# A change to a kernel

A Trainium2 kernel in Tile. Each change is traced through the code before it is run; then its result is given, and at the end why.

## The inputs

From the reference program:

~~~python
D_MODEL = 1024
BATCH = 1
SEQ = 256
DEPTH = 1
EPS = 1e-6
NEG_INF = -1e30
FORCE_SCORE = 1e9
ROPE_THETA = 500000.0
Q_BLOCK = 128
A_HEADS = 8
A_KV_HEADS = 2
A_HEAD_DIM = 64
A_ROPE_DIM = A_HEAD_DIM // 4
CMP_LEN = 32
CMP_STRIDE = 16
CMP_HIDDEN = 256
SLC_LEN = 64
SLC_TOPK = 16
WINDOW = 512
A_WIDTH = A_HEADS * A_HEAD_DIM
A_KV_WIDTH = A_KV_HEADS * A_HEAD_DIM
B_HEADS = 8
Q_LORA = 256
KV_LORA = 128
B_NOPE = 64
B_ROPE = 32
B_V = 64
B_QK = B_NOPE + B_ROPE
B_WIDTH = B_HEADS * B_V
MIX_WIDTH = A_WIDTH + B_WIDTH
IN_SIZES = (A_WIDTH, A_KV_WIDTH, A_KV_WIDTH, A_KV_WIDTH, A_KV_WIDTH, A_KV_WIDTH, A_KV_WIDTH,
            3 * A_HEADS, Q_LORA, KV_LORA, B_ROPE)
IN_WIDTH = sum(IN_SIZES)
P_HEADS = 8
N_KEYS = 128
N_EXPERTS = N_KEYS * N_KEYS
P_KEY_DIM = 256
P_TOPK = 16
P_CHUNK = 128
kernel_name = 'hybrid_nsa_mla_peer_layer'
~~~

The reference program's inputs, by name, type and shape:

~~~text
x: float32 [1, 256, 1024]
positions: int32 [1, 256]
norm1_gain: float32 [1, 1024]
w_in: float32 [1, 1024, 1720]
nsa_q_gain: float32 [1, 64]
nsa_kc_gain: float32 [1, 64]
nsa_ks_gain: float32 [1, 64]
nsa_kw_gain: float32 [1, 64]
cmp_pos: float32 [1, 32, 64]
cmp_k_w1: float32 [1, 2048, 256]
cmp_k_w2: float32 [1, 256, 64]
cmp_v_w1: float32 [1, 2048, 256]
cmp_v_w2: float32 [1, 256, 64]
mla_q_lora_gain: float32 [1, 256]
mla_w_uq: float32 [1, 256, 768]
mla_kv_lora_gain: float32 [1, 128]
mla_w_ukv: float32 [1, 128, 1024]
mla_q_gain: float32 [1, 96]
mla_k_gain: float32 [1, 96]
out_gain_a: float32 [1, 512]
out_gain_b: float32 [1, 512]
w_out: float32 [1, 1024, 1024]
norm2_gain: float32 [1, 1024]
peer_w_q: float32 [1, 1024, 2048]
peer_sub_keys: float32 [1, 8, 2, 128, 128]
peer_u: float32 [1, 16384, 1024]
peer_v: float32 [1, 16384, 1024]
~~~

## The kernel

This version passes the check below. Parts that the changes do not touch are left out, as marked.

~~~python
import numpy as np
import concourse.bacc as _bacc
import concourse.bass as bass
import concourse.tile as tile
from concourse import mybir
from concourse.bass_utils import run_bass_kernel_spmd
F32 = mybir.dt.float32
F32R = mybir.dt.float32r
F16 = mybir.dt.float16
BF16 = mybir.dt.bfloat16
I32 = mybir.dt.int32
U32 = mybir.dt.uint32
AF = mybir.ActivationFunctionType
ALU = mybir.AluOpType
AX = mybir.AxisListType
PSUM = bass.MemoryType.PSUM
EPS = 1e-6
NEG = -1e30
LOWEST = -3e38
ROPE_THETA = 500000.0
GSCALE = 32768.0
MAGIC = 12582912.0
TWO_PI = 6.283185307179586
PI_DOWN = 3.1415925025939941
C_ID = 0
C_SEL = 128
C_BLK = 256
C_CMN = 264
C_CM1 = 296
C_INV = 328
C_IOTA = 344
C_TRI = 472
C_I16 = 600
C_ONE = 616
C_N = 617
P_G1 = 0
P_G2 = 8
P_OG = 16
P_QL = 24
P_KVL = 26
P_POS = 27
P_N = 43
R_Q = 0
R_KS = 64
R_KW = 128
R_KC = 192
R_BQ = 256
R_BK = 352
R_N = 448
WIN_GROUPS = (256, 184, 256, 256, 256, 256, 256)
# ... lines 51 to 72 left out
def body(tc, nc, ap, dbg=None):
    V, A, T, G, S = nc.vector, nc.scalar, nc.tensor, nc.gpsimd, nc.sync
    def tap(name, src):
        if dbg and name in dbg:
            S.dma_start(out=ap["dbg_" + name], in_=src)
    from contextlib import ExitStack
    with ExitStack() as ctx:
        pool = lambda name, bufs, **k: ctx.enter_context(tc.tile_pool(name=name, bufs=bufs, **k))
# ... lines 81 to 86 left out
        big = tc.alloc_tile_pool(name="big", bufs=1)
        def slot(i, name, dt=F32):
            return big.tile([128, 4096], dt, tag="b%d" % i, name=name)
        class Ring:
            def __init__(self, ap, size, n):
                self.ap, self.size, self.n, self.i = ap, size, n, 0
            def __call__(self, w=None):
                o = (self.i % self.n) * self.size
                self.i += 1
                return self.ap[:, o:o + (w or self.size)]
        class Ring2:
            def __init__(self, aps):
                self.aps, self.i = aps, 0
            def __call__(self):
                self.i += 1
                return self.aps[(self.i - 1) % len(self.aps)]
        def bank(name, tag="ps"):
            return ps.tile([128, 512], F32, tag=tag, name=name, bufs=4 if tag == "ps" else 2)
        def accum(name):
            return acc.tile([128, 512], F32, tag="acc", name=name)
        nraw = [0]
        def raw(name, mixed=False):
            nraw[0] += 1
            t = "raw" if not mixed else ("raw", "lo", "lo", "raw", "lo", "raw", "lo")[nraw[0] % 7]
            return (rawp if t == "raw" else ring).tile([128, 1024], F32, tag=t, name=name)
        def small(shape, name, dt=F32, bufs=None):
            return sm.tile(shape, dt, tag=name, name=name, bufs=bufs or 2)
        def mm3(out, ahi, alo, bhi, blo, start, stop):
            T.matmul(out, lhsT=ahi, rhs=bhi, start=start, stop=False)
            T.matmul(out, lhsT=ahi, rhs=blo, start=False, stop=False)
            T.matmul(out, lhsT=alo, rhs=bhi, start=False, stop=stop)
        def rsqrt(out, ss, n, p=128, m=1):
            x = small([128, 16], "rs_x")[:p, :m]
            V.tensor_scalar(x, ss, 1.0 / n, EPS, op0=ALU.mult, op1=ALU.add)
            G.tensor_tensor(out, x, mhalf[:p, :m], op=ALU.pow)
        mhalf = cst.tile([128, 16], F32, name="mhalf")
        G.memset(mhalf, -0.5)
        fe = slot(0, "fe")
        r_tsf = Ring(fe[:, 0:1024], 512, 2)
        r_rt1 = Ring(fe[:, 1024:1536], 256, 2)
        r_rt2 = Ring(fe[:, 1536:2048], 256, 2)
        r_sq = Ring(fe[:, 2048:3072], 512, 2)
        r_pc = Ring(fe[:, 3072:3328], 128, 2)
        r_cqn = Ring(fe[:, 3328:4096], 384, 2)
        xx = slot(1, "xx")
        x = xx[:, 0:2048].rearrange("p (t d) -> p t d", t=2)
        xs1 = xx[:, 2048:4096]
        xs = xs1.rearrange("p (t d) -> p t d", t=2)
        con = cst.tile([128, C_N], F32, name="con")
        ident = con[:, C_ID:C_ID + 128]
        one = con[:, C_ONE:C_ONE + 1]
        pp = cst.tile([128, P_N], F32, name="pp")
        posi = cst.tile([128, 3], I32, name="posi")
        iot = cst.tile([128, 128, 4], F16, name="iot")
        posf = cst.tile([128, 3], F32, name="posf")
        xnT = cst.tile([128, 8, 2, 256], F32R, name="xnT", tag="xT")
        wsm = slot(5, "wsm")
        wuq = wsm[:, 0:1536].rearrange("p (k n) -> p k n", k=2)
        wukv = wsm[:, 1536:2560]
        r_P = Ring(wsm[:, 0:2560], 512, 5)
        w2 = wsm[:, 2560:2816].rearrange("p (a b n) -> p a b n", a=2, b=2)
        gA = wsm[:, 2816:3584].rearrange("p (h d) -> p h d", h=12)
        gB = wsm[:, 3584:3584 + 256]
        gKC, gBQ, gBK = gB[:, 0:64], gB[:, 64:160], gB[:, 160:256]
        cm = slot(6, "cm")
        kT2 = cm[:, 0:1024].rearrange("p (v g t) -> p v g t", v=2, g=2)
        VCb = cm[:, 0:512].rearrange("p (m d) -> p m d", m=8)
        blk = cm[:, 1024:3072].rearrange("p (v c g n) -> p v c g n", v=2, c=16, g=2)
        hg = cm[:, 3072:3328].rearrange("p (v f n) -> p v f n", v=2, f=2)
        kc = cm[:64, 3328:3392]
        vc = cm[:64, 3392:3456]
        Z = cm[:64, 3456:3584]
        kcT = cm[:, 3584:3648]
        rope = cm[:, 3648:3840].rearrange("p (a n) -> p a n", a=4)
        tri = cm[:, 3840:3968].bitcast(BF16).rearrange("p (a n) -> p a n", a=2)
        trim, idb = tri[:, 0, :], tri[:, 1, :]
        zer = cm[:, 3968:4096].bitcast(BF16)
        scrB = slot(7, "scrB")
        sqb = scrB[:, 0:768]
        qn = scrB[:, 768:1536].rearrange("p (h d) -> p h d", h=8)
        kn = scrB[:, 1536:2304].rearrange("p (h d) -> p h d", h=8)
        qas = [scrB[:, o:o + 768].rearrange("p (h d) -> p h d", h=12) for o in (2304, 0)]
        cqT = scrB[:, 3072:3584].rearrange("p (k t) -> p k t", k=2)
        ckvT = scrB[:, 3584:3840]
        misc = cst.tile([128, 120], F32, name="misc")
        gate = misc[:, 0:48].rearrange("p (t n) -> p t n", t=2)
        rkr = misc[:, 48:112].rearrange("p (t n) -> p t n", t=2)
        krss = misc[:, 112:114]
        ro = misc[:, 114:118].rearrange("p (t n) -> p t n", t=2)
        qkB = slot(4, "qkB")
        qTb = qkB[:, 0:2048].rearrange("p (h t) -> p h t", h=8)
        kTb = qkB[:, 2048:4096].rearrange("p (h t) -> p h t", h=8)
        qTa = xs1[:, 0:1024].rearrange("p (r t) -> p r t", r=4)
        kTa = xs1[:, 1024:1536].rearrange("p (b t) -> p b t", b=2)
        vA = xs1[:, 1536:2048].rearrange("p (t n) -> p t n", t=2)
        vB = ring.tile([128, 1024], F32, tag="hi", name="vB").rearrange("p (t n) -> p t n", t=2)
        PT = [ring.tile([128, 1024], F32, tag="hi", name="PT") for k in range(2)]
        r_PT = Ring2([t[:, q * 512:(q + 1) * 512] for t in PT for q in range(2)])
        tsls = [slice(tt * 128, (tt + 1) * 128) for tt in range(2)]
        offs = np.cumsum([0] + [8 * g for g in WIN_GROUPS])
        class Side:
            def __init__(self, depth):
                self.depth, self.todo, self.live, self.i = depth, [], [], 0
            def add(self, *units):
                self.todo += units
            def step(self, n=1):
                for _ in range(n):
                    if self.i >= len(self.live):
                        self.i = 0
                        if self.todo and len(self.live) < self.depth:
                            self.live.append(self.todo.pop(0))
                    if not self.live:
                        return
                    if next(self.live[self.i], "end") == "end":
                        self.live.pop(self.i)
                    else:
                        self.i += 1
            def has(self, u):
                return u in self.todo or u in self.live
            def drain(self):
                while self.todo or self.live:
                    self.step()
        def load_pack(src, w, name):
            r = [raw(name, True)[:, :4 * w] for q in range(2)]
            for q in range(2):
                S.dma_start(out=r[q], in_=src[:, q * 4 * w:(q + 1) * 4 * w])
            return r
        def split_pack(r, i, w, name):
            d = slot(i, name, F32R)
            hi, lo = d[:, :8 * w], d[:, 2048:2048 + 8 * w]
            out = (hi.rearrange("p (k n) -> p k n", k=8), lo.rearrange("p (k n) -> p k n", k=8))
            def half(q, e=None, lo_now=True, hi_now=True):
                cs = slice(q * 4 * w, (q + 1) * 4 * w)
                if hi_now:
                    A.activation(out=hi[:, cs], in_=r[q], func=AF.Copy)
                if not lo_now:
                    return
                if (e or (V, G)[q]) is V:
                    V.tensor_tensor(lo[:, cs], r[q], hi[:, cs].bitcast(F32), op=ALU.subtract)
                else:
                    for u in range(2):
                        us = slice(cs.start + u * 2 * w, cs.start + (u + 1) * 2 * w)
                        G.tensor_tensor(lo[:, us], r[q][:, u * 2 * w:(u + 1) * 2 * w], hi[:, us].bitcast(F32), op=ALU.subtract)
            return out, half
        def transposed_split(src, gain_col, dst, tt, ring_f):
            fs = []
            for kk in range(2):
                b = bank("tx")
                for k in range(4):
                    c = kk * 4 + k
                    T.transpose(b[:, k * 128:(k + 1) * 128], src[:, c * 128:(c + 1) * 128], ident)
                yield
                f = ring_f().rearrange("p (k n) -> p k n", k=4)
                fs.append(f)
                V.tensor_tensor(f, b.rearrange("p (k n) -> p k n", k=4),
                                pp[:, gain_col + kk * 4:gain_col + kk * 4 + 4, None].broadcast_to((128, 4, 128)), op=ALU.mult)
                A.activation(out=dst[:, kk * 4:kk * 4 + 4, 0, tt * 128:(tt + 1) * 128], in_=f, func=AF.Copy)
                yield
            for kk in range(2):
                V.tensor_tensor(dst[:, kk * 4:kk * 4 + 4, 1, tt * 128:(tt + 1) * 128], fs[kk],
                                dst[:, kk * 4:kk * 4 + 4, 0, tt * 128:(tt + 1) * 128].bitcast(F32), op=ALU.subtract)
        def mm_pack(o, tt, w, xT=xnT):
            hi, lo = w
            for n, (q, ww) in enumerate(((0, hi), (1, hi), (0, lo))):
                for k in range(8):
                    T.matmul(o, lhsT=xT[:, k, q, tsls[tt]], rhs=ww[:, k, :], start=(n == 0 and k == 0), stop=(n == 2 and k == 7))
                yield
        def all_of(*gens):
            for g in gens:
                yield from g
        def do(gen):
            for _ in gen:
                pass
        cosf, sinf, nsin = rope[:, 2, :], rope[:, 3, :], rope[:, 0, :]
        def rotate(X, H, half, col, step, p=128, dst=None):
            cv = cosf[:p, col * 16:(col + 1) * 16:step][:, None, None, :].broadcast_to((p, H, 2, half))
            sv = sinf[:p, col * 16:(col + 1) * 16:step][:, None, :].broadcast_to((p, H, half))
            nv = nsin[:p, col * 16:(col + 1) * 16:step][:, None, :].broadcast_to((p, H, half))
            t1 = r_rt1(H * 2 * half)[:p].rearrange("p (h a f) -> p h a f", h=H, a=2)
            t2 = r_rt2(H * 2 * half)[:p].rearrange("p (h a f) -> p h a f", h=H, a=2)
            Xv = X.rearrange("p h (a f) -> p h a f", a=2)
            D = Xv if dst is None else dst.rearrange("p h (a f) -> p h a f", a=2)
            V.tensor_tensor(t1, Xv, cv, op=ALU.mult)
            V.tensor_tensor(t2[:, :, 0, :], Xv[:, :, 1, :], nv, op=ALU.mult)
            V.tensor_tensor(t2[:, :, 1, :], Xv[:, :, 0, :], sv, op=ALU.mult)
            V.tensor_tensor(D, t1, t2, op=ALU.add)
        def rope_tables():
            ang, kf = rope[:, 0, :], rope[:, 1, :]
# ... lines 275 to 277 left out
            V.tensor_scalar(kf, ang, 1.0 / TWO_PI, None, op0=ALU.mult)
            V.tensor_scalar(kf, kf, MAGIC, None, op0=ALU.add)
            V.tensor_scalar(kf, kf, MAGIC, None, op0=ALU.subtract)
            c1 = 6.28125
            c2 = float(np.float32(round((TWO_PI - c1) * 2 ** 20) / 2 ** 20))
            c3 = float(np.float32(TWO_PI - c1 - c2))
            for c in (c1, c2, c3):
                V.scalar_tensor_tensor(ang, kf, -c, ang, op0=ALU.mult, op1=ALU.add)
            V.tensor_scalar(ang, ang, PI_DOWN, -PI_DOWN, op0=ALU.min, op1=ALU.max)
            A.activation(out=sinf, in_=ang, func=AF.Sin)
            V.scalar_tensor_tensor(kf, ang, -1.0, ang, op0=ALU.mult, op1=ALU.max)
            V.tensor_scalar(kf, kf, -1.0, TWO_PI / 4, op0=ALU.mult, op1=ALU.add)
            A.activation(out=cosf, in_=kf, func=AF.Sin)
            V.tensor_scalar(nsin, sinf, -1.0, None, op0=ALU.mult)
        def low_post(tt, b):
            sq = r_sq()
            ss = small([128, 2], "l_ss")
            A.activation(out=sq[:, 0:256], in_=b[:, 0:256], func=AF.Square, accum_out=ss[:, 0:1])
# ... lines 296 to 305 left out
            V.tensor_scalar(cqn[tt][:, 256:384], b[:, 256:384], rr[:, 1:2], None, op0=ALU.mult)
            V.tensor_scalar(gate[:, tt, :], gate[:, tt, :], 1.0, None, op0=ALU.add)
            V.reciprocal(gate[:, tt, :], gate[:, tt, :])
        kv6 = cm[:, 0:1024].rearrange("p (v g n c l) -> p v g n c l", v=2, g=2, n=16, c=8)
        def kv_T(w):
            b = bank("kvT")
            for v in range(2):
                for n, (q, ww) in enumerate(((0, w[0]), (1, w[0]), (0, w[1]))):
# ... lines 314 to 318 left out
            for g in range(2):
                A.activation(out=kT2[0:64, :, g, :], in_=bv[g * 64:(g + 1) * 64, :, :], func=AF.Copy)
                V.tensor_copy(kT2[64:128, :, g, 0:255], bv[g * 64:(g + 1) * 64, :, 1:256])
            yield
        def blocks():
            for v in range(2):
                for ch in range(2):
                    for g in range(2):
                        G.tensor_tensor(blk[:, v, ch * 8:ch * 8 + 8, g, 0:15],
                                        kv6[:, v, g, ch:ch + 15, :, 0].rearrange("p n c -> p c n"),
                                        pp[:, P_POS + ch * 8:P_POS + ch * 8 + 8, None].broadcast_to((128, 8, 15)), op=ALU.add)
                yield
        def b_T(tt):
            bt = bank("lowT")
            for k in range(3):
                T.transpose(bt[:, k * 128:(k + 1) * 128], cqn[tt][:, k * 128:(k + 1) * 128], ident)
            V.tensor_tensor(cqT[:, :, tsls[tt]], bt[:, 0:256].rearrange("p (k t) -> p k t", k=2),
                            pp[:, P_QL:P_QL + 2, None].broadcast_to((128, 2, 128)), op=ALU.mult)
            V.tensor_scalar(ckvT[:, tsls[tt]], bt[:, 256:384], pp[:, P_KVL:P_KVL + 1], None, op0=ALU.mult)
        def b_proj(tt):
            tsl = tsls[tt]
            ssq = small([128, 16], "b_ss")
            rb = small([128, 16], "b_rs")
            bk = bank("bk")
            T.matmul(bk, lhsT=ckvT[:, tsl], rhs=wukv[:, 0:512], start=True, stop=True)
            sqk = r_sq()
            A.activation(out=sqk, in_=bk, func=AF.Square)
            bq = []
            for i in range(2):
                b = bank("bq%d" % i)
                bq.append(b)
                for k in range(2):
                    T.matmul(b[:, :384], lhsT=cqT[:, k, tsl], rhs=wuq[:, k, i * 384:(i + 1) * 384], start=(k == 0), stop=(k == 1))
                A.activation(out=sqb[:, i * 384:(i + 1) * 384], in_=b[:, :384], func=AF.Square)
            V.tensor_reduce(out=ssq[:, 8:16], in_=sqk.rearrange("p (h d) -> p h d", h=8), axis=AX.X, op=ALU.add)
            V.tensor_scalar(ssq[:, 8:16], ssq[:, 8:16], krss[:, tt:tt + 1], None, op0=ALU.add)
            yield
            bvv = bank("bv")
            T.matmul(bvv, lhsT=ckvT[:, tsl], rhs=wukv[:, 512:1024], start=True, stop=True)
            A.activation(out=vB[:, tt, :], in_=bvv, func=AF.Copy)
            V.tensor_reduce(out=ssq[:, 0:8], in_=sqb.rearrange("p (h d) -> p h d", h=8), axis=AX.X, op=ALU.add)
            rsqrt(rb, ssq, 96.0, 128, 16)
            yield
# ... lines 362 to 370 left out
        def b_qkT(tt):
            for src, dst in ((kn, kTb), (qn, qTb)):
                for i in range(2):
                    bt = bank("bT")
                    for h in range(4):
                        T.transpose(bt[:96, h * 128:(h + 1) * 128], src[:, i * 4 + h, :], ident)
                    A.activation(out=dst[:96, i * 4:(i + 1) * 4, tsls[tt]], in_=bt[:96, :].rearrange("p (h t) -> p h t", h=4), func=AF.Copy)
                    yield
        def a_norm(tt, b, lo, hi):
            n = hi - lo
            qa = qas[tt][:, lo:hi, :]
            bv = b[:, :n * 64].rearrange("p (h d) -> p h d", h=n)
            ssq = small([128, 8], "a_ss")[:, :n]
            rb = small([128, 8], "a_rs")[:, :n]
            sq = r_sq()[:, :n * 64]
            A.activation(out=sq, in_=b[:, :n * 64], func=AF.Square)
            V.tensor_reduce(out=ssq, in_=sq.rearrange("p (h d) -> p h d", h=n), axis=AX.X, op=ALU.add)
            if n == 4:
                A.activation(out=vA[:, tt, :], in_=b[:, 256:512], func=AF.Copy)
            rsqrt(rb, ssq, 64.0, 128, n)
            yield
            V.tensor_tensor(qa, bv, rb[:, :, None].broadcast_to((128, n, 64)), op=ALU.mult)
            V.tensor_tensor(qa, qa, gA[:, lo:hi, :], op=ALU.mult)
            rotate(qa[:, :, 0:16], n, 8, tt, 2)
            yield
        def a_qT(tt):
            bt = bank("aT")
            for r in range(4):
                T.transpose(bt[:, r * 128:(r + 1) * 128], qas[tt][:, 2 * r:2 * r + 2, :], ident)
            A.activation(out=qTa[:, :, tsls[tt]], in_=bt.rearrange("p (r t) -> p r t", r=4), func=AF.Copy)
            yield
        def a_kT(tt):
            bt = bank("aT2")
            for r in range(2):
                T.transpose(bt[:, r * 128:(r + 1) * 128], qas[tt][:, 8 + 2 * r:10 + 2 * r, :], ident)
            A.activation(out=kTa[:, :, tsls[tt]], in_=bt[:, :256].rearrange("p (r t) -> p r t", r=2), func=AF.Copy)
            yield
        w1t = {}
        def load_w1():
            for v in range(2):
                for ch in range(4):
                    t = raw("w1", True)
                    S.dma_start(out=t, in_=ap["w1"][v][:, ch * 1024:(ch + 1) * 1024])
                    w1t[v, ch] = t.rearrange("p (c m) -> p c m", c=4)
        def hidden(v, bh):
            for half in range(2):
                o = bh[:, (v * 2 + half) * 64:(v * 2 + half + 1) * 64]
                for c in range(16):
                    T.matmul(o, lhsT=w1t[v, c // 4][:, c % 4, half * 128:(half + 1) * 128], rhs=blk[:, v, c, :, :], start=(c == 0), stop=(c == 15))
                    if c % 4 == 3:
                        yield
        def compress_out(bh):
            A.activation(out=hg, in_=bh[:, :256].rearrange("p (v f n) -> p v f n", v=2, f=2), func=AF.Gelu_apprx_tanh)
            yield
            b2 = bank("cmp2")
            for v in range(2):
                for half in range(2):
                    T.matmul(b2[:64, v * 64:(v + 1) * 64], lhsT=hg[:, v, half, :], rhs=w2[:, v, half, :], start=(half == 0), stop=(half == 1))
            ssc = small([64, 1], "c_ss")
            rsc = small([64, 1], "c_rs")
            A.activation(out=kc, in_=b2[:64, 0:64], func=AF.Square, accum_out=ssc)
            A.activation(out=vc, in_=b2[:64, 64:128], func=AF.Copy)
            rsqrt(rsc, ssc, 64.0, 64, 1)
            yield
            V.scalar_tensor_tensor(kc, b2[:64, 0:64], rsc, gKC[:64, :], op0=ALU.mult, op1=ALU.mult)
            rotate(kc[:, None, 0:16], 1, 8, 2, 2, p=64)
            for g in range(2):
                V.tensor_copy(Z[g * 32:(g + 1) * 32, g * 64:(g + 1) * 64], kc[g * 32:(g + 1) * 32, :])
            yield
            b3 = bank("kcT")
            T.transpose(b3[:, 0:64], Z, ident[:64, :64])
            T.matmul(b3[:, 64:128], lhsT=con[:64, C_SEL:C_SEL + 128], rhs=vc, start=True, stop=True)
            V.tensor_copy(kcT, b3[:, 0:64])
            V.tensor_tensor(VCb, b3[:, 64:128][:, None, :].broadcast_to((128, 8, 64)),
                            con[:, C_BLK:C_BLK + 8, None].broadcast_to((128, 8, 64)), op=ALU.mult)
            yield
        ev = [0]
        def evac(dst, src):
            ev[0] = (ev[0] + 1) % 3
            if ev[0] == 0:
                V.tensor_copy(dst, src)
            else:
                A.activation(out=dst, in_=src, func=AF.Copy)
        def finish(o, tt, ab):
            ov = o.rearrange("p (c t) -> p c t", c=4)
            s2 = r_sq().rearrange("p (c t) -> p c t", c=4)
            f = r_tsf().rearrange("p (c t) -> p c t", c=4)
            V.tensor_tensor(f, ov, pp[:, P_OG + ab * 4:P_OG + ab * 4 + 4, None].broadcast_to((128, 4, 128)), op=ALU.mult)
            h = mixT[:, ab * 4:ab * 4 + 4, 0, tsls[tt]]
            A.activation(out=h, in_=f, func=AF.Copy)
            V.tensor_tensor(mixT[:, ab * 4:ab * 4 + 4, 1, tsls[tt]], f, h.bitcast(F32), op=ALU.subtract)
            A.activation(out=s2, in_=ov, func=AF.Square)
            yield
            b = bank("o_ss")
            for c in range(4):
                T.matmul(b[:, 0:1], lhsT=s2[:, c, :], rhs=one, start=(c == 0), stop=(c == 3))
            rsqrt(ro[:, tt, ab:ab + 1], b[:, 0:1], 512.0, 128, 1)
            yield
        def unit_B(tt, hp, o):
# ... lines 470 to 472 left out
            h0 = hp * hb
            b = bank("sB")
            bs = b.rearrange("p (h n) -> p h n", h=hb)
            for hh in range(hb):
# ... lines 477 to 479 left out
            su = small([128, 4], "suB", bufs=6)
            V.tensor_reduce(out=nm[:, :hb], in_=bs, axis=AX.X, op=ALU.max, negate=True)
            yield
            P = r_P().rearrange("p (h n) -> p h n", h=hb)
# ... lines 484 to 489 left out
            yield
            bt = bank("pTB")
            btv = bt.rearrange("p (h c q) -> p h c q", h=hb, c=nkc)
            for hh in range(hb):
                for c in range(nkc):
                    T.transpose(btv[:, hh, c, :], P[:, hh, c * 128:(c + 1) * 128], ident)
            pt = r_PT()
            evac(pt, bt)
            yield
            ptv = pt.rearrange("p (h c q) -> p h c q", h=hb, c=nkc)
# ... lines 500 to 509 left out
        def unit_A(tt, rr, g, o):
            nk = 128 * (tt + 1)
            nkc = tt + 1
            n2 = 2 * len(rr)
            gs = slice(g * 64, (g + 1) * 64)
            b = bank("sA")
            bs = b.rearrange("p (r b n) -> p r b n", r=len(rr), b=2)
            for i, r in enumerate(rr):
                T.matmul(bs[:, i], lhsT=qTa[gs, r, tsls[tt]], rhs=kTa[gs, :, :nk], start=(i == 0), stop=False)
            b2 = b.rearrange("p (m n) -> p m n", m=n2)
            T.matmul(b2[:, :, nk - 128:nk], lhsT=idb, rhs=trim[:, None, :].broadcast_to((128, n2, 128)), start=False, stop=True)
            nm = small([128, 4], "nmA", bufs=6)[:, :n2]
            su = small([128, 4], "suA", bufs=6)[:, :n2]
            V.tensor_reduce(out=nm, in_=b2, axis=AX.X, op=ALU.max, negate=True)
            yield
            P = r_P().rearrange("p (m n) -> p m n", m=n2)
            for m in range(n2):
                A.activation(out=P[:, m, :], in_=b2[:, m, :], func=AF.Exp, bias=nm[:, m:m + 1], accum_out=su[:, m:m + 1])
            yield
            V.reciprocal(su, su)
            gv = gate[:, tt, :].rearrange("p (b r g) -> p r g b", b=3, r=4)
            sv = su.rearrange("p (r b) -> p r b", b=2)
            V.tensor_tensor(sv, sv, gv[:, rr[0]:rr[-1] + 1, g, 1:3], op=ALU.mult)
            for m in range(n2):
                V.tensor_scalar(P[:, m, :], P[:, m, :], su[:, m:m + 1], None, op0=ALU.mult)
            yield
            bt = bank("pTA")
            btv = bt.rearrange("p (m c q) -> p m c q", m=n2, c=nkc)
            for m in range(n2):
                for c in range(nkc):
                    T.transpose(btv[:, m, c, :], P[:, m, c * 128:(c + 1) * 128], ident)
            pt = r_PT()
            evac(pt, bt)
            held[g] = pt.rearrange("p (r b c q) -> p r b c q", b=2, c=nkc, q=128)
            yield
            if g == 0:
                return
            for i, r in enumerate(rr):
                for br in range(2):
                    for c in range(nkc):
                        for gg in range(2):
                            T.matmul(o[gg * 64:(gg + 1) * 64, r * 128:(r + 1) * 128],
                                     lhsT=vA[:, c, br * 128 + gg * 64:br * 128 + (gg + 1) * 64], rhs=held[gg][:, i, br, c, :],
                                     start=False, stop=(r == 3 and br == 1 and c == nkc - 1))
            yield
            if rr[-1] == 3:
                yield from finish(o, tt, 0)
        def open_A(o):
            T.matmul(o, lhsT=zer[:, 0:128], rhs=zer[:, None, 0:256].broadcast_to((128, 2, 256)), start=True, stop=False)
            yield
        def unit_C(tt, o):
            b = bank("sC")
            for r in range(4):
                T.matmul(b[:, r * 64:(r + 1) * 64], lhsT=qTa[:, r, tsls[tt]], rhs=kcT, start=True, stop=True)
            pc = r_pc().rearrange("p (m n) -> p m n", m=8)
            m8 = small([128, 8], "m8")
            V.tensor_tensor(pc, b[:, 0:256].rearrange("p (m n) -> p m n", m=8)[:, :, 0:16],
                            con[:, C_CMN + tt * 16:C_CMN + tt * 16 + 16][:, None, :].broadcast_to((128, 8, 16)), op=ALU.add)
            V.tensor_reduce(out=m8, in_=pc, axis=AX.X, op=ALU.max)
            V.tensor_tensor(pc, pc, m8[:, :, None].broadcast_to((128, 8, 16)), op=ALU.subtract)
            yield
            A.activation(out=pc, in_=pc, func=AF.Exp)
            yield
            V.tensor_reduce(out=m8, in_=pc, axis=AX.X, op=ALU.add)
            V.reciprocal(m8, m8)
            V.tensor_tensor(m8, m8, gate[:, tt, 0:8], op=ALU.mult)
            V.tensor_tensor(pc, pc, m8[:, :, None].broadcast_to((128, 8, 16)), op=ALU.mult)
            V.tensor_tensor(pc, pc, con[:, C_CM1 + tt * 16:C_CM1 + tt * 16 + 16][:, None, :].broadcast_to((128, 8, 16)), op=ALU.mult)
            yield
            bt = bank("pTC")
            T.transpose(bt[:, 0:128], pc, ident)
            pcT = cm[:, 512 + tt * 128:640 + tt * 128]
            V.tensor_copy(pcT, bt[:, 0:128])
            yield
            for r in range(4):
                T.matmul(o[:, r * 128:(r + 1) * 128], lhsT=VCb[:, 2 * r:2 * r + 2, :], rhs=pcT, start=False, stop=False)
            yield
        h = x
        hs = nc.dram_tensor("hs", (256, 1024), F32, kind="Internal").ap()
        with tc.manual_schedule():
            S.dma_start(out=x[:, 0, :], in_=ap["x"][0:128, :])
            S.dma_start(out=x[:, 1, :], in_=ap["x"][128:256, :])
            S.dma_start(out=ident, in_=ap["con"][:, C_ID:C_ID + 128])
            win = {}
            def load_win(gi):
                win[gi] = load_pack(ap["win"][:, offs[gi]:offs[gi + 1]], WIN_GROUPS[gi], "win")
            def split_win(gi, halves=(0, 1)):
                if 0 in halves:
                    win[gi] = split_pack(win[gi], (2, 3)[gi % 2], WIN_GROUPS[gi], "win%d" % gi)
                for q in halves:
                    win[gi][1](q)
            G.memset(posi, 0)
            G.memset(cm[:, 1024:3072], 0.0)
            S.dma_start(out=pp, in_=ap["pp"])
            load_win(0)
            load_win(1)
            S.dma_start(out=con[:, 128:C_N], in_=ap["con"][:, 128:C_N])
            for tt in range(2):
                S.dma_start(out=posi[:, tt:tt + 1], in_=bass.AP(tensor=ap["pos"].tensor, offset=tt * 128, ap=[[1, 128], [1, 1]]))
            for g in range(2):
                S.dma_start(out=posi[g * 32:g * 32 + 15, 2:3], in_=bass.AP(tensor=ap["pos"].tensor, offset=31, ap=[[16, 15], [1, 1]]))
            rows = ap["rows"].tensor
            S.dma_start(out=gB, in_=bass.AP(tensor=rows, offset=R_KC, ap=[[0, 128], [1, 256]]))
            load_win(2)
            S.dma_start(out=wsm[:, 0:2560], in_=ap["wu"])
            S.dma_start(out=gA[:, 0:8, :], in_=bass.AP(tensor=rows, offset=R_Q, ap=[[0, 128], [0, 8], [1, 64]]))
            S.dma_start(out=gA[:, 8:10, :], in_=bass.AP(tensor=rows, offset=R_KS, ap=[[0, 128], [0, 2], [1, 64]]))
            S.dma_start(out=gA[:, 10:12, :], in_=bass.AP(tensor=rows, offset=R_KW, ap=[[0, 128], [0, 2], [1, 64]]))
            S.dma_start(out=w2, in_=ap["w2"])
            A.activation(out=misc[:, 118:119], in_=mhalf[:, 0:1], func=AF.Square)
            ss1 = small([128, 2], "n_ss")
            rs1 = small([128, 2], "n_rs")
            for tt in range(2):
                A.activation(out=xs[:, tt, :], in_=x[:, tt, :], func=AF.Square, accum_out=ss1[:, tt:tt + 1])
                rsqrt(rs1[:, tt:tt + 1], ss1[:, tt:tt + 1], 1024.0, 128, 1)
                V.tensor_scalar(xs[:, tt, :], x[:, tt, :], rs1[:, tt:tt + 1], None, op0=ALU.mult)
            G.memset(Z, 0.0)
            G.memset(zer, 0.0)
            tx = [transposed_split(xs[:, tt, :], P_G1, xnT, tt, (r_tsf, Ring(scrB[:, 0:1024], 512, 2))[tt]) for tt in range(2)]
            win[0] = split_pack(win[0], 2, 256, "win0")
            next(tx[0])
            win[0][1](0, G)
            next(tx[0])
            next(tx[0])
            next(tx[0])
            win[0][1](1, lo_now=False)
# ... lines 636 to 646 left out
            V.tensor_copy(trim, con[:, C_TRI:C_TRI + 128])
            V.tensor_copy(idb, ident)
            V.tensor_copy(iot, con[:, C_IOTA:C_IOTA + 128, None].broadcast_to((128, 128, 4)))
            cqn = [r_cqn(), r_cqn()]
# ... lines 651 to 677 left out
            next(bp[0])
            do(mm_pack(aq[0][:, 256:512], 0, win[4][0]))
            next(bp[1])
            next(bp[1])
            do(mm_pack(aq[1][:, 256:512], 1, win[4][0]))
            do(b_qkT(0))
            load_w1()
            split_win(6)
            next(bp[1])
            an = [a_norm(tt, aq[tt], 0, 8) for tt in range(2)]
            next(an[0])
            next(an[1])
            do(bl)
            side = Side(6)
            ak = [bank("ak", "lg"), bank("ak", "lg")]
            do(mm_pack(ak[0][:, 0:256], 0, win[5][0]))
            do(an[0])
            do(mm_pack(ak[1][:, 0:256], 1, win[5][0]))
            do(b_qkT(1))
            do(an[1])
            mixT = slot(3, "mix", F32R).rearrange("p (c s t) -> p c s t", c=8, s=2)
            oB = [accum("oB"), accum("oB")]
            side.add(*[unit_B(tt, hp, oB[1 - tt]) for tt in (1, 0) for hp in range(4 if tt else 2)])
            for tt in range(2):
                for _ in mm_pack(ak[tt][:, 256:512], tt, win[6][0]):
                    side.step(2)
                do(a_norm(tt, ak[tt], 8, 12))
            wos = {}
            wo_slot = (2, 7, 4, 6)
            def load_wo(n):
                wos[n] = load_pack(ap["wout"][:, n * 2048:(n + 1) * 2048], 256, "wo")
            def split_wo(n):
                wos[n] = split_pack(wos[n], wo_slot[n], 256, "wo%d" % n)
            bh = bank("hid", "lg")
            hid = hidden(0, bh)
            for i, _ in enumerate(hid):
                if i in (1, 2):
                    do(a_qT(i - 1))
                if i in (4, 5):
                    do(a_kT(i - 4))
                side.step(2)
            load_wo(0)
            hid = hidden(1, bh)
            for i, _ in enumerate(hid):
                side.step(2)
            load_wo(1)
            def flow(n):
                for _ in range(n):
                    side.step()
                    tick[0] += 1
                    if tick[0] % 4 == 0:
                        next(wo_parts, None)
            def wo_all():
                for n in range(3):
                    split_wo(n)
                    for q in range(2):
                        wos[n][1](q)
                        yield
                    if n < 2:
                        load_wo(n + 2)
            tick = [0]
            wo_parts = wo_all()
            oA = [accum("oA"), accum("oA")]
            side.add(open_A(oA[0]))
            ua = [unit_A(1, (r,), g, oA[0]) for r in range(4) for g in range(2)]
            side.add(*ua[:4])
            co = compress_out(bh)
            next(co)
            for i in range(3):
                side.step(8)
                next(co)
            side.add(unit_C(1, oA[0]))
            side.add(*ua[4:])
            side.add(open_A(oA[1]), unit_C(0, oA[1]))
            side.add(*[unit_A(0, rr, g, oA[1]) for rr in ((0, 1), (2, 3)) for g in range(2)])
            while side.has(ua[-1]):
                flow(1)
            xtT = cst.tile([128, 8, 2, 256], F32R, name="xtT", tag="xT")
            def wo_mm(tt, n, ab):
                o = bank("wo", "lg")[:, 0:256]
                hi, lo = wos[n][0]
                for m, (q, ww) in enumerate(((0, hi), (1, hi), (0, lo))):
                    for c in range(4):
                        cc = ab * 4 + c
                        T.matmul(o, lhsT=mixT[:, cc, q, tsls[tt]], rhs=ww[:, cc, :], start=(m == 0 and c == 0), stop=(m == 2 and c == 3))
                    yield
                hv = h[:, tt, n * 256:(n + 1) * 256]
                V.scalar_tensor_tensor(hv, o, ro[:, tt, ab:ab + 1], hv, op0=ALU.mult, op1=ALU.add)
                if ab == 0:
                    A.activation(out=hx[tt][:, n * 256:(n + 1) * 256], in_=hv, func=AF.Square, accum_out=s4[tt][:, n:n + 1])
            hx = [raw("hx") for tt in range(2)]
            s4 = [small([128, 4], "n2_s4") for tt in range(2)]
            def norm2(tt):
                S.dma_start(out=hs[tt * 128:(tt + 1) * 128, :], in_=h[:, tt, :])
                ss = small([128, 1], "n2_ss")
                rs = small([128, 1], "n2_rs")
                V.tensor_reduce(out=ss, in_=s4[tt], axis=AX.X, op=ALU.add)
                rsqrt(rs, ss, 1024.0, 128, 1)
                for q in range(4):
                    qs = slice(q * 256, (q + 1) * 256)
                    V.tensor_scalar(hx[tt][:, qs], h[:, tt, qs], rs, None, op0=ALU.mult)
            for n in range(4):
# ... lines 780 to 799 left out
        B = bpool.tile([128, 128, 256], F32, name="B")
# ... lines 801 to 817 left out
        rq = cst.tile([128, 16], F32, name="rq")
        idx = cst.tile([128, 2, 256], F16, name="idx")
        gf = cst.tile([128, 2, 256], F16, name="gf")
        S.dma_start(out=keys, in_=ap["keys"])
        state = {"done": 0, "routed": 0, "scores": 0}
        NQ, NU = 16, 128
        N = NQ + 2 * NU
        raws, parts, pend = {}, {}, {}
        def load(s):
            if s >= N:
                return
            r = raw("raw")
            if s < NQ:
                src = ap["wq"][:, s * 1024:(s + 1) * 1024]
            elif s < NQ + NU:
                src = ap["u"][s - NQ]
            else:
                src = ap["v"][:, (s - NQ - NU) * 1024:(s - NQ - NU + 1) * 1024]
            S.dma_start(out=r, in_=src)
            raws[s] = r
        def split(s):
            if s >= N:
                return
            src = raws.pop(s)
            hi = ring.tile([128, 1024], F32R, tag="hi", name="hi")
            lo = ring.tile([128, 1024], F32R, tag="lo", name="lo")
            A.activation(out=hi, in_=src, func=AF.Copy)
            e = G if (s < NQ + NU and s % 2) else V
            e.tensor_tensor(lo, src, hi.bitcast(F32), op=ALU.subtract)
            parts[s] = (hi, lo)
            if s >= NQ + NU + 3:
                wsplit(s - NQ - NU - 1)
        wparts = {}
        def wsplit(j):
            w = ring.tile([128, 2, 256], F32R, tag="w", name="w", bufs=2)
            A.activation(out=w[:, 0, :], in_=B[:, j, :], func=AF.Copy)
            V.tensor_tensor(w[:, 1, :], B[:, j, :], w[:, 0, :].bitcast(F32), op=ALU.subtract)
            wparts[j] = w
        def xproj(out, s):
            hi, lo = parts.pop(s)
            hv = hi.rearrange("p (k m) -> p k m", k=8)
            lv = lo.rearrange("p (k m) -> p k m", k=8)
            for q in range(2):
                for k in range(8):
                    T.matmul(out, lhsT=hv[:, k, :], rhs=xtT[:, k, q, :], start=(k == 0 and q == 0), stop=False)
            for k in range(8):
                T.matmul(out, lhsT=lv[:, k, :], rhs=xtT[:, k, 0, :], start=False, stop=(k == 7))
        def topk_steps(tt):
# ... lines 866 to 880 left out
            for q in range(2):
                hs_ = slice(q * 4, q * 4 + 4)
                V.tensor_tensor(cand[:, hs_], tv[:, hs_, 0, :, None].broadcast_to((128, 4, 16, 16)), tv[:, hs_, 1, None, :].broadcast_to((128, 4, 16, 16)), op=ALU.add)
                yield 1.1
            for h in range(8):
# ... lines 886 to 905 left out
            for w in range(2):
                for q in range(2):
# ... lines 908 to 913 left out
                    yield 1.1
                    V.tensor_reduce(out=res[:, w, q * 64:(q + 1) * 64], in_=e3, axis=AX.X, op=ALU.add)
                    yield 1.1
            s8 = small([128, 8], "s8")
            V.tensor_reduce(out=s8, in_=g, axis=AX.X, op=ALU.add)
            V.reciprocal(s8, s8)
            V.tensor_scalar(s8, s8, GSCALE, None, op0=ALU.mult)
            V.tensor_tensor(g, g, s8[:, :, None].broadcast_to((128, 8, 16)), op=ALU.mult)
            yield 0.6
        def topk_out(tt):
            bt = bank("rT")
            for i in range(3):
                T.transpose(bt[:, i * 128:(i + 1) * 128], res[:, i, :], ident)
            tsl = slice(tt * 128, (tt + 1) * 128)
            yield None
            V.tensor_copy(idx[:, :, tsl], bt[:, 0:256].rearrange("p (a t) -> p a t", a=2))
            V.tensor_copy(gf[:, 0, tsl], bt[:, 256:384])
            V.tensor_tensor(gf[:, 1, tsl], bt[:, 256:384], gf[:, 0, tsl], op=ALU.subtract)
            yield 0.8
        def onehots(t4):
            tsl = slice(t4 * 4, t4 * 4 + 4)
            o2 = small([128, 128, 4], "o2", F16, bufs=1)
            o = small([128, 3, 128, 4], "oh", F16)
            bc = lambda a: a[:, None, tsl].broadcast_to((128, 128, 4))
            V.tensor_tensor(o[:, 0], iot, bc(idx[:, 0, :]), op=ALU.is_equal)
            V.tensor_tensor(o2, iot, bc(idx[:, 1, :]), op=ALU.is_equal)
            for q in range(2):
                V.tensor_tensor(o[:, 1 + q], o2, bc(gf[:, q, :]), op=ALU.mult)
            return o
        def route_mm(o):
            b = acc.tile([128, 512], F32, tag="acc", name="g").rearrange("p (i j) -> p i j", i=4)
            for i in range(4):
                for q in range(2):
                    T.matmul(b[:, i, :], lhsT=o[:, 0, :, i], rhs=o[:, 1 + q, :, i], start=(q == 0), stop=(q == 1))
            return b
        def route_out(b, t4):
            n = state["done"]
            bv = b.rearrange("p i j -> p j i")
            tsl = slice(t4 * 4, t4 * 4 + 4)
            V.tensor_tensor(B[:, :n, tsl], bv[:, :n, :], B[:, :n, tsl], op=ALU.mult)
            if n < 128:
                A.activation(out=B[:, n:, tsl], in_=bv[:, n:, :], func=AF.Copy)
            state["routed"] = t4 * 4 + 4
        def work_steps():
# ... lines 958 to 971 left out
        def work_for(us):
            credit[0] = min(credit[0] + us, 4.0)
            while credit[0] > 0:
                c = next(work, None)
                if c is None:
                    break
                credit[0] -= c
        work = work_steps()
        with tc.manual_schedule():
# ... lines 981 to 985 left out
            bss = acc.tile([128, 512], F32, tag="acc", name="qss")
            b = None
            for s in range(NQ):
                load(s + 5)
                split(s + 3)
                if s % 2 == 0:
                    b = bank("q")
                m2 = s // 2
                xproj(b[:, (s % 2) * 256:(s % 2) * 256 + 256], s)
                if s % 2 == 0:
                    if s:
                        pend["scores"]()
                    continue
                A.activation(out=qT[:, 2 * m2:2 * m2 + 2, :], in_=b.rearrange("p (m t) -> p m t", m=2), func=AF.Copy)
                sqv = sqq[:, (m2 % 2) * 512:(m2 % 2 + 1) * 512]
                A.activation(out=sqv, in_=b, func=AF.Square)
                G.tensor_tensor(sqv[:, 0:256], sqv[:, 0:256], sqv[:, 256:512], op=ALU.add)
                def scores(m2=m2, sqv=sqv):
                    for tt in range(2):
                        T.matmul(bss[:, tt * 8 + m2:tt * 8 + m2 + 1], lhsT=sqv[:, tt * 128:(tt + 1) * 128], rhs=one, start=True, stop=True)
                    bs = bank("s")
                    for tt in range(2):
                        for i in range(2):
                            m = 2 * m2 + i
                            T.matmul(bs[:, (tt * 2 + i) * 128:(tt * 2 + i + 1) * 128], lhsT=qT[:, m, tt * 128:(tt + 1) * 128],
                                     rhs=keys[:, m * 128:(m + 1) * 128], start=True, stop=True)
                    A.activation(out=sc[:, :, 2 * m2:2 * m2 + 2, :], in_=bs.rearrange("p (t m n) -> p t m n", t=2, m=2), func=AF.Copy)
                    state["scores"] = 2 * m2 + 2
                pend["scores"] = scores
                if s > 2:
                    work_for(4.4)
            for s in range(NQ, NQ + NU):
# ... lines 1018 to 1020 left out
                if s % 2 == 0:
                    b = bank("a")
                xproj(b[:, (s % 2) * 256:(s % 2) * 256 + 256], s)
                if j == 126:
# ... lines 1025 to 1031 left out
                if s % 2:
# ... lines 1033 to 1035 left out
                    if td < 256:
                        A.activation(out=dst[:, :, td:], in_=bv[:, :, td:], func=AF.Gelu_apprx_tanh)
                    if td > 0:
                        if j < 127:
                            a = ring.tile([128, 2, 256], F32, tag="w", name="gl", bufs=2)
                        else:
                            a = raw("gl")[:, 0:512].rearrange("p (j t) -> p j t", j=2)
                        A.activation(out=a[:, :, :td], in_=bv[:, :, :td], func=AF.Gelu_apprx_tanh)
                        V.tensor_tensor(dst[:, :, :td], a[:, :, :td], dst[:, :, :td], op=ALU.mult)
                    state["done"] = j + 1
                td = state["routed"]
                work_for(3.4 - (0 if s % 2 else 1.6) - (0.6 if td and s % 2 else 0))
            ya = [[bank("y") for n in range(2)] for tt in range(2)]
            for s in range(NQ + NU, N):
                j = s - NQ - NU
# ... lines 1051 to 1055 left out
                for tt in range(2):
                    tsl = slice(tt * 128, (tt + 1) * 128)
                    for q, src in ((0, hi), (0, lo), (1, hi)):
                        for n in range(2):
# ... lines 1060 to 1064 left out
        for tt in range(2):
            for n in range(2):
                hv = hr[tt][:, n * 512:(n + 1) * 512]
                V.scalar_tensor_tensor(hv, ya[tt][n], 1.0 / GSCALE, hv, op0=ALU.mult, op1=ALU.add)
                S.dma_start(out=ap["out"][tt * 128:(tt + 1) * 128, n * 512:(n + 1) * 512], in_=hv)
IN_SIZES = (512, 128, 128, 128, 128, 128, 128, 24, 256, 128, 32)
def layout(x, positions, norm1_gain, w_in,
# ... lines 1072 to 1084 left out
    w = n(w_in)[0].reshape(8, 128, -1)
    win = np.concatenate([w[:, :, g].transpose(1, 0, 2).reshape(128, -1) for g in groups], axis=1)
    col = lambda v, k: n(v)[0].reshape(k, 128).T
    oga = n(out_gain_a)[0].reshape(2, 4, 64).transpose(0, 2, 1).reshape(128, 4)
    pp = np.concatenate([col(norm1_gain, 8), col(norm2_gain, 8), oga, col(out_gain_b, 4),
                         col(mla_q_lora_gain, 2), col(mla_kv_lora_gain, 1),
                         n(cmp_pos)[0].reshape(16, 128).T], axis=1)
    rows = np.concatenate([n(v)[0] for v in (nsa_q_gain, nsa_ks_gain, nsa_kw_gain, nsa_kc_gain, mla_q_gain, mla_k_gain)])[None, :]
    wukv = n(mla_w_ukv)[0].reshape(128, 8, 2, 64).transpose(0, 2, 1, 3).reshape(128, 1024)
# ... lines 1094 to 1107 left out
def kernel(x, positions, norm1_gain, w_in,
# ... lines 1109 to 1120 left out
    ap = {k: nc.dram_tensor(k, a.shape, mybir.dt.from_np(a.dtype), kind="ExternalInput").ap() for k, a in arrays.items()}
    ap["out"] = nc.dram_tensor("out", (256, 1024), F32, kind="ExternalOutput").ap()
# ... lines 1123 to 1127 left out
~~~

## The check

Each version is built for the chip and then run in the instruction-level simulator with its race detector on. The run must end, and the outputs must be finite and agree with the reference within bounds. A version can fail by a data race, a semaphore race, a deadlock, NaN or inf, wrong values, a read of memory that it has not written, or a refusal by the build. The simulator fills memory that was never written with NaN and refuses most reads of bytes that still belong to an earlier tile. Tile gives a tile its slot at its first write; tiles of one tag take their slots in the order in which the code first writes them, while other ready work may be reordered; a deadlock over slots is found when the kernel is built. The race detector takes semaphore waits and drains, with what follows from them, as order. Queue order serves between TensorE's matmuls and transposes, except in the row-tile case below; on another engine it does not order a compute instruction's write after an earlier compute instruction's read, whatever the distance. It also counts as data races, when nothing orders them, two engines on one PSUM bank and 32-partition quadrant, reads included; two matmuls from different row tiles of one tiling mode into one bank and quadrant; and two Pool instructions in which different Q7 cores both read or both write the same 16 partitions, the cores being counted from each operand's start partition. A wait on an engine's compute instruction covers its earlier compute instructions. Most reads of SBUF or PSUM bytes last written under another tensor's name are refused, padding included.

## Change 1, to the kernel above

~~~diff
--- before.py
+++ after.py
@@ -412,15 +412,23 @@
                     t = raw("w1", True)
                     S.dma_start(out=t, in_=ap["w1"][v][:, ch * 1024:(ch + 1) * 1024])
                     w1t[v, ch] = t.rearrange("p (c m) -> p c m", c=4)
-        def hidden(v, bh):
+        def hidden(v):
+            b = bank("hid", "lg")
+            for c in range(16):
+                q = slice((c % 4) * 32, (c % 4 + 1) * 32)
+                T.matmul(b[q, 0:256], lhsT=blk[:, v, c, :, :], rhs=w1t[v, c // 4][:, c % 4, :], start=(c < 4), stop=(c >= 12))
+                if c % 4 == 3:
+                    yield
+            hs_ = r_sq()[:, 0:256]
+            A.activation(out=hs_, in_=b[:, 0:256], func=AF.Copy)
+            yield
+            bt = bank("hidT")[:, 0:256]
             for half in range(2):
-                o = bh[:, (v * 2 + half) * 64:(v * 2 + half + 1) * 64]
-                for c in range(16):
-                    T.matmul(o, lhsT=w1t[v, c // 4][:, c % 4, half * 128:(half + 1) * 128], rhs=blk[:, v, c, :, :], start=(c == 0), stop=(c == 15))
-                    if c % 4 == 3:
-                        yield
-        def compress_out(bh):
-            A.activation(out=hg, in_=bh[:, :256].rearrange("p (v f n) -> p v f n", v=2, f=2), func=AF.Gelu_apprx_tanh)
+                T.transpose(bt[:, half * 128:(half + 1) * 128], hs_[:, half * 128:(half + 1) * 128], ident)
+            V.tensor_reduce(out=hg[:, v], in_=bt.rearrange("p (f c n) -> p f n c", f=2, c=4), axis=AX.X, op=ALU.add)
+            yield
+        def compress_out():
+            A.activation(out=hg, in_=hg, func=AF.Gelu_apprx_tanh)
             yield
             b2 = bank("cmp2")
             for v in range(2):
@@ -708,8 +716,7 @@
                 wos[n] = load_pack(ap["wout"][:, n * 2048:(n + 1) * 2048], 256, "wo")
             def split_wo(n):
                 wos[n] = split_pack(wos[n], wo_slot[n], 256, "wo%d" % n)
-            bh = bank("hid", "lg")
-            hid = hidden(0, bh)
+            hid = hidden(0)
             for i, _ in enumerate(hid):
                 if i in (1, 2):
                     do(a_qT(i - 1))
@@ -717,7 +724,7 @@
                     do(a_kT(i - 4))
                 side.step(2)
             load_wo(0)
-            hid = hidden(1, bh)
+            hid = hidden(1)
             for i, _ in enumerate(hid):
                 side.step(2)
             load_wo(1)
@@ -741,7 +748,7 @@
             side.add(open_A(oA[0]))
             ua = [unit_A(1, (r,), g, oA[0]) for r in range(4) for g in range(2)]
             side.add(*ua[:4])
-            co = compress_out(bh)
+            co = compress_out()
             next(co)
             for i in range(3):
                 side.step(8)
~~~

### Trace

1. Hunks in order.
- `hidden` loses `bh`. It takes one `lg` bank per call, runs 16 matmuls into 32-partition slices `b[q, 0:256]`, copies to a 256-column piece of `r_sq`, transposes into a `ps` bank named `hidT`, and reduces over `c` into `hg[:, v]`.
- `compress_out` loses `bh`, and its Gelu now runs in place on `hg`.
- The callers drop `bh = bank("hid", "lg")` and pass only `v`.
- `co = compress_out()` follows.
- No explicit semaphore is touched.

2. Operand swap. Before, `lhsT` was a 128-column slice of w1 and `rhs` was `blk[:, v, c, :, :]`. The output was `o = bh[:, (v * 2 + half) * 64:...]`, 128 partitions by 64 columns. Now `lhsT=blk[:, v, c, :, :]` and `rhs=w1t[v, c // 4][:, c % 4, :]`. The w1 tile is 1024 wide viewed with c=4, so `rhs` is [128, 256], which matches the 256 columns of the output. The contraction stays over 128 partitions. The product is the transpose of the old one, so the hidden index runs along the free dimension and the block index along partitions.

3. How many columns does the new stationary operand have? `blk = cm[:, 1024:3072].rearrange("p (v c g n) -> p v c g n", v=2, c=16, g=2)`. The slice holds 3072 - 1024 = 2048 elements. The named factors give 2 * 16 * 2 = 64, so n = 2048 / 64 = 32. `blk[:, v, c, :, :]` is therefore [128, 2, 32], which is 64 columns, not 32. Could n be 16, since only `0:15` is written by `blocks`? At n = 16 the view would need 1024 columns, and the slice has 2048. The old code agrees with 64: `o` is 64 columns wide for the same operand as `rhs`, `kc` and `vc` have 64 partitions, and `Z[g * 32:(g + 1) * 32, ...]` is written from `kc` with each group at a stride of 32.

4. What does the output offer? `q = slice((c % 4) * 32, (c % 4 + 1) * 32)`.
- c=0 gives partitions 0:32, c=1 gives 32:64, c=3 gives 96:128.
- Middle trip c=6 gives 64:96, and c=15 gives 96:128.
- Every output is [32, 256].

A matmul computes `lhsT.T @ rhs`, as the Trainium skill's TensorE page states, so a [128, 64] stationary operand makes 64 output partitions. On the first trip, 64 rows of result meet a 32-partition output. At c = 3 a 64-partition result starting at 96 would end at 160, past the 128 partitions of PSUM. The operands are inconsistent from c = 0 in the first call, before any data exists.

5. Does another line make the shapes agree? The reduction reads `bt.rearrange("p (f c n) -> p f n c", f=2, c=4)` with `bt` 256 wide, so n = 256 / 8 = 32 and the reduced shape is [128, 2, 32]. The destination is `hg[:, v]`, from `hg = cm[:, 3072:3328].rearrange("p (v f n) -> p v f n", v=2, f=2)`. There n = 256 / 4 = 64, so the destination is [128, 2, 64]. That is 128 elements against 64 results. Both new operations assume 32 block columns in total, while the buffers hold 64. The mismatch is systematic, and no printed line redefines `blk` or `hg`.

6. Accumulation flags, taken apart from the shape. `start=(c < 4)` marks the first matmul of each of the four quadrants, and `stop=(c >= 12)` the last. The Trainium skill's PSUM page has `first_mm` clear one bank only on the quadrants written. With true 32-row outputs, c=1 would thus leave quadrant 0 alone. All 16 matmuls use the full 128-row contraction, so they share one row tile and the different-row-tile hazard does not arise. The flags would be sound for M=32. For M=64, c=1 with start would also clear quadrant 2, but no legal output exists to carry that case.

7. Banks. `bank("hid", "lg")` is first written at c=0 of each call. The `lg` tag has two slots, and the earlier `ak` pair holds both until its readers finish. Those readers are `do(a_norm(tt, ak[tt], 8, 12))`, issued before `hidden(0)`. The second `hid` takes the other slot, or the first once its `AF.Copy` read is done. No slot cycle shows here.

8. Generator trips. The old generator yielded 8 times. The new one yields 4 times in the c loop, once after the copy and once after the reduction, which is 6 values, i = 0..5. The caller needs i in (1, 2) and (4, 5), so `a_qT` and `a_kT` for both tiles are still emitted. `side.step(2)` runs less often per call, but leftover units stay in `side`, which is stepped later. This closes.

9. Other operands. `hs_` is [128, 256] in SBUF, and each transpose reads a 128-by-128 piece with `ident`, giving a [128, 128] output, which is legal. The `hs_` ring slot is one of two 512-column pieces also used by `finish`. All such tiles belong to `fe`, whose accesses are tracked. In-place Gelu on `hg` is elementwise, with `hg` written for v=0 and v=1 beforehand if the reductions were legal.

10. Weighing. The ring reuse, flags, bank slots and generator counts close. The shapes do not: the first new matmul pairs 64 stationary columns with a 32-partition output, and the reduction later pairs 64 results with 128 destinations. The first is met while the kernel is being built, on every schedule and for any input. The c=3 case could otherwise appear as an out-of-bounds access, but construction meets c=0 first. The forecast is that the build refuses the matmul operands.

Verdict before the run: the build refuses it (chance of passing: 2 in 100).

### Result

The version was refused by the build.

~~~text
AssertionError: matmul output partition dimension mismatch: expected 64 (lhsT free dimension), but got 32
  line 1131, in kernel: body(tc, nc, ap)
  line 720, in body: for i, _ in enumerate(hid):
  line 419, in hidden: T.matmul(b[q, 0:256], lhsT=blk[:, v, c, :, :], rhs=w1t[v, c // 4][:, c % 4, :], start=(c < 4), stop=(c >= 12))
~~~

## Trying a fix

Steps 3 and 4 found this fault: the message's 64 is the `lhsT` width counted in step 3, its 32 the slice `q` of step 4. Two 64-partition slices cure it, with matching flags; step 5's reduction needs c=2 as well.

~~~diff
--- before.py
+++ after.py
@@ -416,6 +416,6 @@
             b = bank("hid", "lg")
             for c in range(16):
-                q = slice((c % 4) * 32, (c % 4 + 1) * 32)
-                T.matmul(b[q, 0:256], lhsT=blk[:, v, c, :, :], rhs=w1t[v, c // 4][:, c % 4, :], start=(c < 4), stop=(c >= 12))
+                q = slice((c % 2) * 64, (c % 2 + 1) * 64)
+                T.matmul(b[q, 0:256], lhsT=blk[:, v, c, :, :], rhs=w1t[v, c // 4][:, c % 4, :], start=(c < 2), stop=(c >= 14))
                 if c % 4 == 3:
                     yield
@@ -426,5 +426,5 @@
             for half in range(2):
                 T.transpose(bt[:, half * 128:(half + 1) * 128], hs_[:, half * 128:(half + 1) * 128], ident)
-            V.tensor_reduce(out=hg[:, v], in_=bt.rearrange("p (f c n) -> p f n c", f=2, c=4), axis=AX.X, op=ALU.add)
+            V.tensor_reduce(out=hg[:, v], in_=bt.rearrange("p (f c n) -> p f n c", f=2, c=2), axis=AX.X, op=ALU.add)
             yield
         def compress_out():
~~~

Each matmul now fills 64 partitions, `c < 2` opens both halves once, and the reduction adds two partials into [128, 2, 64]. The remaining risk is the change's shorter generator: 24 side steps instead of 32 during `hidden` may leave a `unit_B` unfinished when `open_A` needs an accumulator. The first `oB` bank is likely free by then, and `hs_` is likely read before its ring slot returns. A pass is expected. Chance of passing: 83 in 100.

The patched version passed the check.

The pass confirms the widened slices, the flags and the reduction together; none of the three was run alone, and nothing was run on a chip. The patch cures the fault. It gives up part of the change's split: two partial sums of 64 partitions instead of four of 32. The forecast's guess about the `oB` bank rests partly on left-out lines 500 to 509 of `unit_B`.

## Why change 1 failed

The deciding rule is the Trainium skill's TensorE page's `lhsT.T @ rhs`: the free size of the stationary operand is the output's partition count. Before the change `blk` was the moving operand, so its width set only the 64 free columns of `o`, and the padding of each group to 32 was harmless; the 128-column slice of `w1t` gave the 128 output partitions.

On a chip. The build refuses this version, so no program exists and nothing reaches a chip.

The trace in hindsight. The forecast was right. Step 3 decided it, by counting the columns of `blk`; step 4 set them against the slice `q`, and both hold. Step 5's second mismatch, in the reduction, lay behind the first stop and was never reached; the patched version reduces over two partials and fills all of `hg[:, v]`. Step 6's rule carries over, but the patched flags are `c < 2` and `c >= 14`, since each quadrant pair now has one first and one last matmul. Step 8's 6 yields, i = 0..5, are unchanged in the patched version, which passed with them.

To carry over. When a change turns a matmul's moving operand into its stationary one, work out the inferred dimension of its view and compare its free size with the output's partition count, then carry the same size through the accumulation flags and the reduction that follows.
